# Two-layer mixer: top-k attention, relative-bias attention and mLSTM branches

A Trainium2 kernel in raw Bass, and a series of changes to it. Each change is traced through the code, then its result is given.

The kernel runs two layers over 512 tokens of width 1024. PE, ACT and DVE walk the same Python list `SEQUENCE`, and each issues its own part of each step. For an attention item, PE writes scores into one of two `ps_s` banks, DVE masks them into a slot of `prob` and finds the row maximum, and ACT applies `Exp` in place. PE then transposes the slot into `ps_t`, ACT copies that to `prob_t`, and PE multiplies by the values into `ps_o`, which DVE normalises once per group. Counting semaphores such as `score_full`, `max_ready`, `prob_ready`, `turn_full`, `turn_free`, `out_full` and `out_free` order the engines, and `link` makes DVE wait for its own earlier instruction.

## The inputs

The reference program's inputs, by name, type and shape:

~~~text
x: float32 [1, 512, 1024]
norm_g: float32 [2, 1024]
w_in: float32 [2, 1024, 9292]
b_in: float32 [2, 9292]
f_bias: float32 [2, 4]
conv_w: float32 [2, 4, 1024]
conv_b: float32 [2, 1024]
rel_bias: float32 [2, 8, 257]
c_norm_w: float32 [2, 512]
w_branch: float32 [2, 3, 512, 1024]
w_out: float32 [2, 1024, 1024]
final_g: float32 [1024]
~~~

## The kernel

This version passes the check below. Parts that the changes do not touch are left out, as marked.

~~~python
from contextlib import ExitStack
import concourse.bass as bass
from concourse import mybir
F32 = mybir.dt.float32
F32R = mybir.dt.float32r
BF16 = mybir.dt.bfloat16
ALU = mybir.AluOpType
ACT = mybir.ActivationFunctionType
P = 128
DEPTH, SEQ, D = 2, 512, 1024
NT = SEQ // P
DC = D // P
HEADS, HD = 8, 64
IDX_HEADS = 4
TOPK = 128
CH = 4
BR = 4
EPS = 1e-6
NEG = -1.0e30
INADMISSIBLE = -1.0e38
TAKEN = -3.0e38
U_IQ, U_IK, U_SMALL, U_AK, U_AV, U_AQ = 0, 2, 3, 4, 5, 6
U_BQ, U_BK, U_BV, U_CQ, U_CK, U_CV, U_AZ, U_BZ, U_CO, U_CZ = 10, 14, 18, 22, 26, 30, 34, 38, 42, 46
PROJ = 50
MIX = DC * 6
UNITS = PROJ + MIX + DC
U_OUT = PROJ + MIX
PASSES = 3 * DC
XG_UNITS = 3
FREE = 1
SLOTS = 2
RAW = 4
PIECE = 2
RAW_USES = [(UNITS - s + RAW - 1) // RAW for s in range(RAW)]
C_GATE, C_NORM, C_CONVB, C_CONVW, C_CNORM, C_FBIAS, PCOLS = PROJ, 74, 82, 90, 122, 126, 128
K_ID, K_CHUNK, K_CAUSAL, K_COS, K_SIN, KCOLS, K_SEL = 0, 128, 256, 384, 896, 1408, 1408
INDEX_AT = {11: 2, 15: 3}
CUT = ("cut", None)
ROUNDS = {8: 2, 9: 2, 10: 2, 11: 2, 12: 2, 13: 4, 14: 4, 15: 4, 16: 4}
STACK_AT = {}
for n, step in ((2, ("aq_hi", 1)), (4, ("aq_lo", 1)), (9, ("aq_hi", 2)), (11, ("aq_lo", 2)), (17, ("aq_hi", 3)), (19, ("aq_lo", 3)),
                (25, ("bq_hi", 0)), (26, ("bk_hi", 0)), (27, ("bq_lo", 0)), (28, ("bk_lo", 0))):
    STACK_AT[n] = [step]
for h in range(1, HEADS):
    for n, kind in ((28, "bq_hi"), (29, "bk_hi"), (29, "bq_lo"), (30, "bk_lo")):
        STACK_AT.setdefault(n + 4 * h, []).append((kind, h))
def schedule():
    seq = []
    flying = []
    def push(n):
        seq.append(CUT)
        if n is not None:
            seq.append(("scores", n))
        flying.append(n)
        mlstm = any(m is not None and m >= 64 for m in flying[-4:])
        for back, kind in ((1, "exp"), (2, "turn_p"), (3, "values")) if mlstm else ((2, "exp"), (3, "turn_p"), (4, "values")):
            if len(flying) >= back and flying[-back] is not None:
                seq.append((kind, flying[-back]))
    def flush():
        for _ in range(3):
            push(None)
        flying.clear()
    def units(a, b):
        seq.extend(("unit", u) for u in range(a, b))
    def index(t):
        for h in range(IDX_HEADS):
            seq.extend((CUT, ("index", (t, h))))
    def topk(t, a=0, b=TOPK // 8):
        seq.append(("topk", (t, a, b)))
# ... lines 70 to 196 left out
    return seq + [step for g in groups for step in g]
SEQUENCE = schedule()
def order(*kinds):
    steps = [s for s in SEQUENCE if s[0] in kinds]
    return {s: n for n, s in enumerate(steps)}, len(steps)
SCORE_USE, SCORE_USES = order("index", "scores")
SCORE_STEPS = sorted(SCORE_USE, key=SCORE_USE.get)
def by_mask(step):
    return step[0] == "scores" and step[1] < 64
def freed(l, use):
    own = [u for u in range(use % 2, SCORE_USES, 2) if not by_mask(SCORE_STEPS[u])]
    return l * len(own) + sum(u <= use for u in own)
SPARE_USE, SPARE_USES = order("turn_iw", "turn_v", "z_a", "z_b", "z_c", "turn_c", "out_gate")
SPARE_USES += 2
ITEMS = 80
GROUPS = 24
ROPE, ROPES = order("rope")
STACK_HI, STACKS = order("iq_hi", "ik_hi", "ak_hi", "aq_hi", "bq_hi", "bk_hi")
STACK_LO, _ = order("iq_lo", "ik_lo", "ak_lo", "aq_lo", "bq_lo", "bk_lo")
DVE_STEPS = 259
def item(n):
    if n < 32:
        return "a", n % HEADS, n // HEADS
    if n < 64:
        return "b", (n - 32) // NT, n % NT
    return "c", (n - 64) // NT, n % NT
def group(n):
    return (n // 4, n % 4, 4) if n < 64 else (n // 2 - 16, n % 2, 2)
def evacs(l, n):
    return l * (PROJ - 1) + (n + 1 if n < U_SMALL else n)
def build(nc, x_in, w_full, w_mix, params_in, rel_in, gains_in, consts_in, out, x_kept):
    ctx = ExitStack()
    with ctx:
        cursor = [(nc.sbuf_base + 63) // 64 * 64]
        def at(name, shape, dt, offset):
            return nc.alloc_sbuf_tensor_at(name, shape, dt, offset=offset)
        def region(size):
            a = cursor[0]
            cursor[0] += (size + 31) // 32 * 32
            assert cursor[0] <= nc.sbuf_usable_end, cursor[0]
            return a
        def sb(name, shape, dt=F32):
            size = mybir.dt.size(dt)
            for s in shape[1:]:
                size *= s
            return at(name, shape, dt, region(size))
        ROW = SEQ * 4
# ... lines 244 to 287 left out
        MASK_AT = {1: 0, 2: 256, 3: 640}
# ... lines 289 to 291 left out
        rel = at("rel", [P, 2, SEQ], F32, r5 + 1152 * 4 + 2 * ROW)
        SUM_AT = [0, 512, 896, 1152]
        decay = at("decay", [CH, 1280], F32, r5)
        run_max = at("run_max", [CH, SEQ], F32, r5 + 1280 * 4)
        assert 1280 * 4 + ROW <= 1152 * 4 + 2 * ROW
        consts = sb("consts", [P, KCOLS])
        ones = sb("ones", [P, SEQ])
        ident_b = sb("ident_b", [P, P], BF16)
        causal_b = sb("causal_b", [P, P], BF16)
        par_next = sb("par_next", [P, PCOLS])
        par = sb("par", [P, PCOLS])
        par_half = sb("par_half", [P, PCOLS])
        par_eighth = sb("par_eighth", [P, PCOLS])
        gains = sb("gains", [P, (DEPTH + 1) * DC])
        prob = sb("prob", [P, 3, SEQ])
        prob_t = sb("prob_t", [P, 2, SEQ])
        turn = sb("turn", [P, SEQ])
        norm = sb("norm", [P, SEQ])
        log1p = source = norm[0:CH, :]
        sel_r = sb("sel_r", [P, CH * P], F32R)
        decay_r = sb("decay_r", [P, 1280], F32R)
# ... lines 313 to 332 left out
        def psum(name):
            return ctx.enter_context(nc.psum_tensor(name, [P, SEQ], F32))
# ... lines 335 to 339 left out
        def sem(name):
            return ctx.enter_context(nc.semaphore(name))
# ... lines 342 to 371 left out
        held = {"pe": sem("pe_held"), "dve": sem("dve_held"), "pool": sem("pool_held")}
        def hold(eng, name):
            eng.sem_inc(held[name], 1)
        block = ctx.enter_context(nc.Block())
        @block.sync
        def _(sp):
            sp.dma_start(ident, consts_in[:, K_ID:K_ID + P]).then_inc(consts_in_s[0], 16)
            for c in range(0, DC, 2):
                sp.dma_start(stage[:, :, c * P:(c + 2) * P], x_in[:, c * P:(c + 2) * P].rearrange("(t p) d -> p t d", p=P))\
# ... lines 381 to 383 left out
            def load(l, u, slot, source, nk, back=RAW):
                sp.wait_ge(split_full, l * UNITS + u + (RAW + 1 - back))
                sp.dma_start(w_raw[:, slot, 0:nk, :], source).then_inc(raw_full[slot], 16)
            def full(n):
                return w_full[bass.ds(n, 1), :, :].rearrange("a p (k c) -> (a p) k c", c=P)
# ... lines 389 to 425 left out
            def split(l, u, slot, raw, nk):
                pool.wait_ge(w_hi_done, l * UNITS + u + 1)
                for k in range(0, nk, PIECE):
                    part = slice(k, k + PIECE)
                    last = pool.tensor_tensor(w_lo[:, slot, part, :], w_raw[:, raw, part, :], w_hi[:, slot, part, :].bitcast(F32),
                                              ALU.subtract)
                last.then_inc(split_full, 1)
# ... lines 433 to 450 left out
        def _(pe):
# ... lines 452 to 462 left out
            pe.wait_ge(const_ready, 3)
            pe.transpose(spare[:, 0:P], ident, ident).then_inc(acc_full, SLOTS)
            def product(l, u, slot, uses, hi, lo, nk, first=0, to=PASSES, per_chunk=None):
                if first == 0:
                    pe.wait_ge(w_hi_done, l * UNITS + u + 1)
                    pe.wait_ge(acc_free[slot], l * (UNITS // 2) + uses + FREE)
                for i in range(first, min(to, 3 * nk)):
                    if i == 2 * nk:
# ... lines 471 to 478 left out
            def use_spare(l, step):
                pe.wait_ge(spare_free, l * SPARE_USES + SPARE_USE[step] + 2 + FREE)
            def norm_sum(n):
                pe.wait_ge(spare_free, n * SPARE_USES + FREE)
                pe.wait_ge(sq_ready, n + 1)
                for t in range(NT):
                    last = pe.matmul(spare[:, t:t + 1], norm[:, t * P:(t + 1) * P], ones[:, 0:1], start=True, stop=True)
                last.then_inc(spare_full, 1)
            def norm_spread(n):
                pe.wait_ge(spread_ready, n + 1)
                pe.matmul(spare[:, :], ones[:, 0:P], turn[:, :], start=True, stop=True).then_inc(spare_full, 1)
            def scores_bank(l, step):
                use = SCORE_USE[step]
                was, of = (use - 2, l) if use >= 2 else (use - 2 + SCORE_USES, l - 1)
                if of >= 0 and by_mask(SCORE_STEPS[was]):
                    pe.wait_ge(max_ready, of * 64 + SCORE_STEPS[was][1] + 1)
                elif of >= 0:
                    pe.wait_ge(score_free[use % 2], freed(of, was) + FREE)
                return ps_s[use % 2]
            for l in range(DEPTH):
                for kind, n in SEQUENCE:
                    step = (kind, n)
                    if kind == "passes":
                        n, first, to = n
                        product(l, n, n % 2, n // 2, h_hi if n >= XG_UNITS else xg_hi, h_lo if n >= XG_UNITS else xg_lo, DC, first, to,
                                (lambda k: pe.wait_ge(xg_ready, l * DC + k + 1)) if n == 0 else
                                (lambda k: pe.wait_ge((h_even, h_odd)[k % 2], l * (DC // 2) + k // 2 + 1)) if n == XG_UNITS else None)
                    elif kind == "norm_sum":
                        norm_sum(l)
# ... lines 508 to 531 left out
                    elif kind == "scores":
# ... lines 533 to 547 left out
                        else:
# ... lines 549 to 553 left out
                            pe.matmul(bank[:, t * P:w], ident_b[:, :], causal_b[:, :], start=False, stop=True).then_inc(score_full, 1)
                            pe.wait_ge(turn_free[n % 2], l * (ITEMS // 2) + n // 2 + FREE)
                            pe.wait_ge(conv_done, l * 2 * CH + 2 * CH)
                            for s in range(t + 1):
                                last = pe.matmul(ps_t[n % 2][:, s * P:(s + 1) * P], ck[:, h, s * P:(s + 1) * P],
                                                 cq[:, h, t * P:w], start=True, stop=True)
                            last.then_inc(turn_full, 1)
                    elif kind == "turn_p":
                        branch, h, t = item(n)
                        if branch != "c":
                            pe.wait_ge(turn_free[n % 2], l * (ITEMS // 2) + n // 2 + FREE)
                            pe.wait_ge(prob_ready, l * ITEMS + n + 1)
                            for s in range(t + 1):
                                last = pe.transpose(ps_t[n % 2][:, s * P:(s + 1) * P], prob[:, n % 3, s * P:(s + 1) * P], ident)
                            last.then_inc(turn_full, 1)
                    elif kind == "values":
                        branch, h, t = item(n)
                        pe.wait_ge(turn_free[n % 2], l * (ITEMS // 2) + n // 2 + 1 + FREE)
                        g, place, size = group(n)
                        if place == 0:
                            pe.wait_ge(out_free, l * GROUPS + g + FREE)
                        if branch != "c":
                            pe.wait_ge(spare_free, l * SPARE_USES + SPARE_USE[("turn_v", U_AV if branch == "a" else U_CQ - 1)] + 3 + FREE)
                            v, f = (av, h // BR * HD) if branch == "a" else (bv, h * HD)
                            for s in range(t + 1):
                                last = pe.matmul(ps_o[:, place * HD:(place + 1) * HD], prob_t[:, n % 2, s * P:(s + 1) * P],
                                                 v[:, s, f:f + HD], start=(s == 0), stop=(s == t))
                        else:
                            pe.wait_ge(spare_free, l * SPARE_USES + SPARE_USE[("turn_v", U_AZ - 1)] + 3 + FREE)
                            pe.wait_ge(ones_col, l + 1)
                            for s in range(t + 1):
                                last = pe.matmul(ps_o[:, place * 2 * P:place * 2 * P + P + 1], prob_t[:, n % 2, s * P:(s + 1) * P],
                                                 cv[:, s, h, :], start=(s == 0), stop=(s == t))
                        last.then_inc(out_full, 1)
                    elif kind in ("z_a", "z_b", "z_c"):
                        use_spare(l, step)
                        if kind == "z_c":
                            pe.wait_ge(normed, l * CH + n + 1)
                        else:
                            pe.wait_ge(out_free, l * GROUPS + (8 if kind == "z_a" else 16) + FREE)
                        for t in range(NT):
                            last = pe.transpose(spare[:, t * P:(t + 1) * P], att[kind[2]][:, t, n * P:(n + 1) * P], ident)
# ... lines 596 to 617 left out
                product(l, U_OUT, 0, U_OUT // 2, merged_hi, merged_lo, DC, per_chunk=
                        lambda k: pe.wait_ge(mix_ready, l * DC + (k + 1 + FREE)))
                product(l, U_OUT + 1, 1, U_OUT // 2, merged_hi, merged_lo, DC)
                with pe.Fori(1, DC // 2) as i:
# ... lines 622 to 634 left out
        def _(act):
# ... lines 636 to 649 left out
            def high_part(l, first, uses, b, nk=DC):
                raw, slot = b % RAW, b % SLOTS
                act.wait_ge(raw_full[raw], (l * RAW_USES[raw] + uses + (b // RAW + 1)) * 16)
                act.wait_ge(acc_full, l * UNITS + first + (b + 1))
                act.activation(w_hi[:, slot, 0:nk, :], w_raw[:, raw, 0:nk, :], ACT.Copy).then_inc(w_hi_done, 1)
            for l in range(DEPTH):
# ... lines 656 to 660 left out
                def z_tile(zn, which):
                    return ((z_tanh[:, :], z[:, :]) if zn < 8 or zn % 2 == 0 else (prob[:, 0, :], prob[:, 1, :]))[which]
# ... lines 663 to 713 left out
                for kind, n in SEQUENCE:
# ... lines 715 to 719 left out
                    elif kind == "norm_sum":
# ... lines 721 to 723 left out
                        act.activation(par[:, :], par_next[:, :], ACT.Copy).then_inc(par_done, 1)
                        act.activation(par_half[:, :], par_next[:, :], ACT.Copy, scale=0.5).then_inc(par_done, 1)
                        act.activation(par_eighth[:, :], par_next[:, :], ACT.Copy, scale=HD ** -0.5).then_inc(par_done, 1)
                        act.wait_ge(par_done, l * 3 + 3 + FREE)
                    elif kind == "h":
                        act.wait_ge(hf_ready, l * DC + n + 1)
# ... lines 730 to 748 left out
                    elif kind == "ak_hi":
                        act.wait_ge(roped, l * ROPES + ROPE[("rope", U_AK)] + 1)
                        act.wait_ge(score_full, l * SCORE_USES + SCORE_USE[("index", (NT - 1, IDX_HEADS - 1))] + 1)
                        for kv in range(2):
                            for p in (0, HD):
                                last = act.activation(ak_s[p:p + HD, kv, 0, :], ak[kv * HD:(kv + 1) * HD, :], ACT.Copy)
                        last.then_inc(stack_hi, 1)
                    elif kind == "aq_hi":
                        act.wait_ge(roped, l * ROPES + ROPES)
                        if n >= 2:
                            act.wait_ge(score_full, l * SCORE_USES + SCORE_USE[("scores", (n - 1) * HEADS - 1)] + 1)
                        for p in (0, HD):
                            g = p // HD * BR
                            last = act.activation(aq_s[p:p + HD, n % 2, g:g + BR, :], aq[p:p + HD, :, n * P:(n + 1) * P], ACT.Copy)
                        last.then_inc(stack_hi, 1)
                    elif kind == "bq_hi":
                        act.wait_ge(evac, evacs(l, U_BV - 1))
                        done = 23 if n == 0 else 27 + 4 * n
                        act.wait_ge(score_full, l * SCORE_USES + SCORE_USE[("scores", done)] + 1)
                        b = n % 2 * HD
                        act.activation(bq_s[n % 2][b:b + HD, :], bq[b:b + HD, n // 2, :], ACT.Copy).then_inc(stack_hi, 1)
# ... lines 770 to 774 left out
                    elif kind == "conv_gate":
                        act.wait_ge(conv_sum, l * 8 + n + 1)
                        act.activation(z_tanh[:, :], turn[:, :], ACT.Tanh, scale=0.5).then_inc(conv_tanh, 1)
                    elif kind == "index":
                        t, h = n
                        use = SCORE_USE[step]
                        act.wait_ge(score_full, l * SCORE_USES + use + 1)
                        if (t, h) > (1, 1):
                            act.wait_ge(score_part, l * 12 + (t - 1) * 4 + h - 1)
                        act.activation(prob[:, h % 2, 0:(t + 1) * P], ps_s[use % 2][:, 0:(t + 1) * P], ACT.Relu)\
                           .then_inc(score_free[use % 2], 1)
                    elif kind == "rel_bias":
                        if n >= 2:
                            act.wait_ge(max_ready, l * 64 + 32 + 4 * (n - 1))
                        act.dma_start(rel[:, n % 2, :], rel_in[bass.ds(l * HEADS + n, 1), :, :].rearrange("a p k -> (a p) k"))\
                           .then_inc(rel_in_s[n % 2], 16)
                    elif kind == "exp":
                        branch, h, t = item(n)
                        if branch != "c":
                            act.wait_ge(max_ready, l * 64 + n + 1)
                            act.activation(prob[:, n % 3, 0:(t + 1) * P], prob[:, n % 3, 0:(t + 1) * P], ACT.Exp,
                                           bias=neg_max[:, n % 4:n % 4 + 1], scale=-1.0,
                                           accum_out=row_sum[:, n % 8:n % 8 + 1]).then_inc(prob_ready, 1)
                        else:
                            use = SCORE_USE[("scores", n)]
                            act.wait_ge(score_full, l * SCORE_USES + use + 1)
                            if n < 67:
                                act.wait_ge(turn_full, l * ITEMS + n - 2)
                            else:
                                act.wait_ge(turn_free[(n - 3) % 2], l * (ITEMS // 2) + (n - 3) // 2 + 1 + FREE)
                            if n == 64:
                                act.wait_ge(spare_free, l * SPARE_USES + SPARE_USE[("turn_c", 0)] + 3 + FREE)
                            for s in range(t + 1):
                                last = act.activation(prob[:, n % 3, s * P:(s + 1) * P], ps_s[use % 2][:, s * P:(s + 1) * P],
                                                      ACT.Exp, bias=source_t[:, s, h:h + 1])
                            last.then_inc(prob_ready, 1)
                            act.wait_ge(prob_ready, l * ITEMS + n + 1)
                            act.sem_inc(score_free[use % 2], 1)
                    elif kind == "turn_p":
                        branch, h, t = item(n)
                        if branch != "c":
                            act.wait_ge(turn_full, l * ITEMS + n + 1)
                            if n >= 2:
                                act.wait_ge(out_full, l * ITEMS + n - 1)
                            act.activation(prob_t[:, n % 2, 0:(t + 1) * P], ps_t[n % 2][:, 0:(t + 1) * P], ACT.Copy)\
                               .then_inc(turn_free[n % 2], 1)
                    elif kind == "y_split":
                        act.wait_ge(gated_ready, l * 12 + n + 1)
                        act.activation((ya_hi, yb_hi, yc_hi)[n // BR][:, n % BR, :], gated[:, :], ACT.Copy).then_inc(y_hi_ready, 1)
                    elif step == ("rows", 0):
                        act.wait_ge(neg_abs, l + 1)
                        act.activation(log1p, log1p, ACT.Exp).then_inc(log_ready, 1)
                        act.wait_ge(log_ready, l * 2 + 1)
                        act.activation(log1p, log1p, ACT.Ln, bias=ones[0:CH, 0:1]).then_inc(log_ready, 1)
                    elif kind == "row_parts":
                        act.wait_ge(rows_ready, l + 1)
                        act.activation(decay_r[0:CH, :], decay[:, :], ACT.Copy).then_inc(rows_hi, 1)
                        act.activation(run_max[:, :], run_max[:, :], ACT.Exp, scale=-1.0).then_inc(floor_ready, 1)
                    elif kind == "deviation":
                        act.wait_ge(var_ready, l + 1)
                        act.activation(dev[:, :, :], dev[:, :, :], ACT.Sqrt).then_inc(dev_ready, 1)
                act.wait_ge(y_ready, l * 12 + 12)
                with act.Fori(0, DC // 2) as i:
                    for j in range(2):
                        for b in range(3):
                            act.wait_ge(acc_full, l * UNITS + i * 12 + (PROJ + 6 * j + b + SLOTS + 1))
                            if b == 0:
                                act.wait_ge(mix_f, l * DC + i * 2 + (j + FREE))
                            act.activation(prob[:, b, :], acc[b % 2][:, :], ACT.Tanh,
                                           bias=par_half[:, bass.ds(i * 2 + (C_GATE + DC * b + j), 1)], scale=0.5).then_inc(gate_ready, 1)
                            act.wait_ge(gate_ready, l * 24 + i * 6 + (3 * j + b + 1))
                            act.sem_inc(acc_free[b % 2], 1)
                            high_part(l, i * 12, i * 3, PROJ + 6 * j + b + 2, DC if b == 0 else BR)
                        high_part(l, i * 12, i * 3, PROJ + 6 * j + 5, BR)
                        high_part(l, i * 12, i * 3, PROJ + 6 * j + 6)
                        act.wait_ge(mix_f, l * DC + i * 2 + (j + 1 + FREE))
                        act.activation(merged_hi[:, bass.ds(i * 2 + j, 1), :], gated[:, :].rearrange("p (a n) -> p a n", a=1), ACT.Copy,
                                       scale=0.5).then_inc(mix_hi, 1)
                        high_part(l, i * 12, i * 3, PROJ + 6 * j + 7)
                act.activation(tok[:, 0:1], ones[:, 0:1], ACT.Sqrt)
# ... lines 855 to 862 left out
            for c in range(DC // 2, DC):
                act.activation(xT[:, c, :], xT[:, c, :], ACT.Copy, scale=gains[:, DEPTH * DC + c:DEPTH * DC + c + 1]).then_inc(post_f[1], 1)
                if c == DC - 3:
                    act.wait_ge(mean_ready, DEPTH + 1)
# ... lines 867 to 873 left out
        def _(dve):
            count = [0]
            def link(ins):
                count[0] += 1
                ins.then_inc(chain, 1)
                dve.wait_ge(chain, base[0] + count[0])
# ... lines 880 to 894 left out
            PRE = count[0]
            count[0] = 0
            def norm_mean(n):
                dve.wait_ge(spare_full, n * SPARE_USES + 1)
                dve.tensor_scalar(tok[:, :], spare[:, 0:NT], 1.0 / D, EPS, ALU.mult, ALU.add).then_inc(mean_ready, 1)
            def norm_factor(n):
                dve.wait_ge(std_ready, n + 1)
                dve.reciprocal(tok[:, :], tok[:, :]).then_inc(tok_ready, 1)
                dve.wait_ge(tok_ready, n + 1)
            def norms(n):
                norm_mean(n)
                norm_factor(n)
                dve.tensor_tensor(turn[:, :].rearrange("p (t q) -> p t q", t=NT), ident.unsqueeze(1).broadcast_to([P, NT, P]),
                                  tok[:, :].unsqueeze(2).broadcast_to([P, NT, P]), ALU.mult).then_inc(spread_ready, 1)
                dve.sem_inc(spare_free, 1)
                dve.wait_ge(spare_full, n * SPARE_USES + 2)
            for l in range(DEPTH):
                base[0] = l * DVE_STEPS + PRE
                count[0] = 0
                def h_lo_part(c):
                    dve.wait_ge(h_hi_ready, l * DC + c + 1)
                    dve.tensor_tensor(h_lo[:, c, :], pad[:, 0, 3:3 + SEQ], h_hi[:, c, :].bitcast(F32), ALU.subtract).then_inc(h_even, 1)
# ... lines 917 to 919 left out
                for kind, n in SEQUENCE:
                    step = (kind, n)
                    if kind == "norm_sum":
                        norms(l)
                        dve.wait_ge(par_done, l * 3 + 1 + FREE)
                    elif kind == "h":
                        if n >= 2:
# ... lines 927 to 931 left out
                    elif kind == "unit" and n == U_SMALL:
                        dve.wait_ge(acc_full, l * UNITS + n + (SLOTS + 1))
                        src = acc[n % 2]
                        dve.wait_ge(par_done, l * 3 + 3 + FREE)
                        dve.tensor_scalar(i_row[:, :], src[32:32 + CH, :], par[32:32 + CH, n:n + 1], None, ALU.add)
                        dve.tensor_scalar(f_row[:, :], src[64:64 + CH, :], par[64:64 + CH, n:n + 1],
# ... lines 938 to 946 left out
                    elif kind == "rope":
# ... lines 948 to 950 left out
                            link(dve.tensor_tensor(t, t, spare[:, :], ALU.mult))
                            link(dve.tensor_scalar(t, t, par[:, n:n + 1], None, ALU.add))
                            if n == XG_UNITS - 1:
                                dve.wait_ge(hf_ready, l * DC + DC)
                                dve.sem_inc(spare_free, 1)
                        swap = [i + 8 if i < 8 else i - 8 if i < 16 else i for i in range(32)]
                        link(dve.stream_shuffle(turn[:, :], t, swap))
                        link(dve.tensor_tensor(turn[:, :], turn[:, :], sin, ALU.mult))
                        link(dve.tensor_tensor(t, t, cos, ALU.mult))
                        dve.tensor_tensor(t, t, turn[:, :], ALU.add).then_inc(roped, 1)
                        dve.wait_ge(roped, l * ROPES + ROPE[step] + 1)
                    elif kind == "index":
                        t, h = n
                        use = SCORE_USE[step]
                        w = (t + 1) * P
                        dve.wait_ge(score_free[use % 2], freed(l, use) + FREE)
                        dst = score[:, t % 2, 0:w]
                        if h == 0:
                            dve.tensor_scalar(dst, prob[:, h % 2, 0:w], iw[:, t, h:h + 1], None, ALU.mult).then_inc(score_part, 1)
                        else:
                            dve.scalar_tensor_tensor(dst, prob[:, h % 2, 0:w], iw[:, t, h:h + 1], dst, ALU.mult, ALU.add)\
                               .then_inc(score_part, 1)
# ... lines 973 to 1010 left out
                                                     bk_s[n % 2][0][p:p + HD, :].bitcast(F32), ALU.subtract)
                        last.then_inc(stack_ready, 1)
                    elif kind == "topk":
                        t, a, b = n
                        s = score[:, t % 2, 0:(t + 1) * P]
                        for _ in range(a, b):
                            link(dve.max(top8[:, :], s))
                            link(dve.match_replace(s, top8[:, :], s, TAKEN))
                        if b == TOPK // 8:
                            link(dve.tensor_scalar(key_mask[:, MASK_AT[t]:MASK_AT[t] + (t + 1) * P], s,
                                                   0.5 * (TAKEN + INADMISSIBLE), NEG, ALU.is_gt, ALU.mult))
                    elif kind == "conv":
                        n, part = n
                        dve.wait_ge(evac, evacs(l, U_CQ + n))
# ... lines 1025 to 1038 left out
                    elif kind == "scores":
                        branch, h, t = item(n)
                        use = SCORE_USE[step]
                        w = (t + 1) * P
                        if branch != "c":
                            dve.wait_ge(score_full, l * SCORE_USES + use + 1)
                            if branch == "b":
                                if t == 0:
                                    dve.wait_ge(rel_in_s[h % 2], l * 64 + 16 * (h // 2 + 1))
                                mask = rel[:, h % 2, SEQ - w:SEQ]
                            else:
                                mask = key_mask[:, MASK_AT[t]:MASK_AT[t] + w] if t else consts[:, K_CHUNK:K_CHUNK + P]
                            dve.tensor_tensor_reduce(out=prob[:, n % 3, 0:w], in0=ps_s[use % 2][:, 0:w], in1=mask, scale=-1.0,
                                                     scalar=3.0e38, op0=ALU.add, op1=ALU.min,
                                                     accum_out=neg_max[:, n % 4:n % 4 + 1]).then_inc(max_ready, 1)
                    elif kind == "turn_p":
                        branch, h, t = item(n)
                        if branch == "c":
                            dve.wait_ge(turn_full, l * ITEMS + n + 1)
                            dve.wait_ge(prob_ready, l * ITEMS + n + 1)
                            dve.wait_ge(out_full, l * ITEMS + n - 1)
                            w = (t + 1) * P
                            dve.scalar_tensor_tensor(prob_t[:, n % 2, 0:w], ps_t[n % 2][:, 0:w], 0.25 * P ** -0.5, prob[:, n % 3, 0:w],
                                                     ALU.mult, ALU.mult).then_inc(turn_free[n % 2], 1)
                    elif kind == "values":
                        branch, h, t = item(n)
                        g, place, size = group(n)
                        if place < size - 1:
                            continue
                        dve.wait_ge(out_full, l * ITEMS + n + 1)
                        if branch != "c":
                            o = n % 8 - 3
                            link(dve.reciprocal(row_inv[:, :], row_sum[:, o:o + 4]))
                            dst = (att["a"][:, t, (h - 3) * HD:(h + 1) * HD].rearrange("p (g d) -> p g d", g=4) if branch == "a"
                                   else att["b"][:, :, h * HD:(h + 1) * HD])
                            dve.tensor_tensor(dst, ps_o[:, 0:4 * HD].rearrange("p (g d) -> p g d", g=4),
                                              row_inv[:, :].unsqueeze(2).broadcast_to([P, 4, HD]), ALU.mult).then_inc(out_free, 1)
                        else:
                            pair = ps_o[:, :].rearrange("p (g c) -> p g c", g=2)
# ... lines 1078 to 1082 left out
                            dve.tensor_tensor(att["c"][:, t - 1:t + 1, h * P:(h + 1) * P], pair[:, :, 0:P],
                                              inv.broadcast_to([P, 2, P]), ALU.mult).then_inc(out_free, 1)
                    elif kind in ("z_a", "z_b", "z_c"):
                        zn = "abc".index(kind[2]) * BR + n
# ... lines 1087 to 1099 left out
                    elif step == ("rows", 0):
                        dve.scalar_tensor_tensor(log1p, f_row[:, :], -1.0, f_row[:, :], ALU.mult, ALU.min).then_inc(neg_abs, 1)
                    elif step == ("rows", 1):
                        dve.wait_ge(log_ready, l * 2 + 2)
                        link(dve.scalar_tensor_tensor(f_row[:, :], f_row[:, :], 0.0, log1p, ALU.min, ALU.subtract))
                        link(dve.tensor_tensor_scan(run_max[:, :], f_row[:, :], i_row[:, :], 0.0, ALU.add, ALU.max))
                    elif kind == "rows":
                        s = n - 2
                        w = SEQ - s * P
                        link(dve.tensor_tensor_scan(decay[:, SUM_AT[s]:SUM_AT[s] + w], ones[0:CH, 0:w], f_row[:, s * P:SEQ], 0.0,
                                                    ALU.mult, ALU.add))
                        link(dve.tensor_tensor(source[:, s * P:(s + 1) * P], i_row[:, s * P:(s + 1) * P],
                                               decay[:, SUM_AT[s]:SUM_AT[s] + P], ALU.subtract))
                        link(dve.tensor_tensor(decay[:, SUM_AT[s]:SUM_AT[s] + w], decay[:, SUM_AT[s]:SUM_AT[s] + w],
                                               run_max[:, s * P:SEQ], ALU.subtract))
                        if s == NT - 1:
# ... lines 1116 to 1125 left out
                    elif kind == "out_gate":
                        dve.wait_ge(spare_full, l * SPARE_USES + SPARE_USE[step] + 3)
                        y = att["c"][:, :, n * P:(n + 1) * P]
                        dve.scalar_tensor_tensor(y, spare[:, :].rearrange("p (t q) -> p t q", t=NT), 1.0, y, ALU.add, ALU.mult)\
                           .then_inc(og_used, 1)
                        dve.wait_ge(og_used, l * CH + n + 1)
                        dve.sem_inc(spare_free, 1)
                        for t in range(NT):
                            link(dve.bn_stats(stats[:, t, :], y[:, t, :]))
                            link(dve.bn_aggr(moments[:, t, n, :], stats[:, t, :]))
                    elif kind == "deviation":
                        dve.tensor_scalar(dev[:, :, :], moments[:, :, :, 1], 4.0 * EPS, None, ALU.add).then_inc(var_ready, 1)
                        dve.wait_ge(dev_ready, l + 1)
                        link(dve.reciprocal(dev[:, :, :], dev[:, :, :]))
                        for h in range(CH):
                            for t in range(NT):
# ... lines 1142 to 1146 left out
                with dve.Fori(0, DC) as j:
                    for b in range(3):
                        dve.wait_ge(acc_full, l * UNITS + j * 6 + (PROJ + 3 + b + SLOTS + 1))
                        dve.wait_ge(gate_ready, l * 24 + j * 3 + (b + 1))
                        if b == 0:
                            dve.wait_ge(mix_ready, l * DC + j + FREE)
                        dve.scalar_tensor_tensor((gated, z, z)[b][:, :], prob[:, b, :], 1.0, acc[(3 + b) % 2][:, :], ALU.add, ALU.mult)\
                           .then_inc(chain_mix, 1)
# ... lines 1155 to 1167 left out
                def x_update(c, chunk, slot):
                    xc, part = xT[:, chunk, :], "p (a n) -> p a n"
                    dve.wait_ge(acc_full, l * UNITS + c + (U_OUT + SLOTS + 1))
                    dve.tensor_tensor(xc, xc, acc[slot][:, :].rearrange(part, a=1), ALU.add).then_inc(x_step, 1)
                    dve.wait_ge(x_step, l * DC + c + (DC + 1))
                    dve.sem_inc(acc_free[slot], 1)
                    dve.tensor_tensor(turn[:, :].rearrange(part, a=1), xc, xc, ALU.mult).then_inc(chain_out, 1)
                    dve.wait_ge(chain_out, l * (2 * DC + 1) + c * 2 + 2)
                    dve.tensor_tensor(norm[:, :], norm[:, :], turn[:, :], ALU.add).then_inc(chain_out, 1)
                    dve.wait_ge(chain_out, l * (2 * DC + 1) + c * 2 + 3)
                def xg_low(c, chunk, gain):
                    dve.wait_ge(xg_hi_done, l * DC + c + (DC + 1))
                    dve.scalar_tensor_tensor(xg_lo[:, chunk, :], xT[:, chunk, :], gain, xg_hi[:, chunk, :].bitcast(F32),
                                             ALU.mult, ALU.subtract).then_inc(xg_ready, 1)
# ... lines 1182 to 1195 left out
            for t in range(NT):
                dve.wait_ge(post_t, 2 * t + 1)
                dve.tensor_scalar(stage[:, t, 0:SEQ], (ps_s, ps_t)[t % 2][0][:, :], tok[:, t:t + 1], None, ALU.mult).then_inc(post_x[0], 1)
def kernel(**inputs):
    import numpy as np
# ... lines 1201 to 1206 left out
    def cols(start):
        return np.arange(start, start + P)
# ... lines 1209 to 1218 left out
    def take(m, c):
        padded = np.concatenate([m, np.zeros(m.shape[:-1] + (1,), f32)], axis=-1)
        return padded[..., c]
    def unit(m, c):
        t = take(m, c)
        return t.reshape(DEPTH, -1, P, P).transpose(0, 2, 1, 3).reshape(DEPTH, P, -1)
# ... lines 1225 to 1228 left out
    def chunks(m):
        return m.reshape(DEPTH, -1, P).transpose(0, 2, 1)
# ... lines 1231 to 1256 left out
    args = [nc.dram_tensor(k, v.shape, mybir.dt.from_np(v.dtype), kind="ExternalInput").ap() for k, v in arrays.items()]
    out = nc.dram_tensor("out", (SEQ, D), F32, kind="ExternalOutput").ap()
    x_kept = nc.dram_tensor("x_kept", (P, DC * SEQ), F32, kind="Internal").ap()
# ... lines 1260 to 1263 left out
~~~

## The check

Each version is built for the chip and then run in the instruction-level simulator with its race detector on. The run must end, and the outputs must be finite and agree with the reference within bounds. A version can fail by a data race (a PSUM bank conflict among them), a semaphore race, a deadlock, NaN or inf, wrong values, a read of memory that it has not written, or a refusal by the build. The simulator fills memory that was never written with NaN and refuses most reads of bytes that still belong to an earlier tile.

## Change 1, to the kernel above

~~~diff
--- before.py
+++ after.py
@@ -34,9 +34,9 @@
 RAW_USES = [(UNITS - s + RAW - 1) // RAW for s in range(RAW)]
 C_GATE, C_NORM, C_CONVB, C_CONVW, C_CNORM, C_FBIAS, PCOLS = PROJ, 74, 82, 90, 122, 126, 128
 K_ID, K_CHUNK, K_CAUSAL, K_COS, K_SIN, KCOLS, K_SEL = 0, 128, 256, 384, 896, 1408, 1408
-INDEX_AT = {11: 2, 15: 3}
+INDEX_AT = {12: 2, 14: 3}
 CUT = ("cut", None)
-ROUNDS = {8: 2, 9: 2, 10: 2, 11: 2, 12: 2, 13: 4, 14: 4, 15: 4, 16: 4}
+ROUNDS = {8: 4, 9: 4, 10: 4, 11: 4, 12: 2, 13: 2, 14: 2, 15: 2, 16: 2}
 STACK_AT = {}
 for n, step in ((2, ("aq_hi", 1)), (4, ("aq_lo", 1)), (9, ("aq_hi", 2)), (11, ("aq_lo", 2)), (17, ("aq_hi", 3)), (19, ("aq_lo", 3)),
                 (25, ("bq_hi", 0)), (26, ("bk_hi", 0)), (27, ("bq_lo", 0)), (28, ("bk_lo", 0))):
@@ -52,12 +52,12 @@
         if n is not None:
             seq.append(("scores", n))
         flying.append(n)
-        mlstm = any(m is not None and m >= 64 for m in flying[-4:])
-        for back, kind in ((1, "exp"), (2, "turn_p"), (3, "values")) if mlstm else ((2, "exp"), (3, "turn_p"), (4, "values")):
+        mlstm = any(m is not None and m >= 64 for m in flying[-5:])
+        for back, kind in ((1, "exp"), (2, "turn_p"), (3, "values")) if mlstm else ((2, "exp"), (4, "turn_p"), (5, "values")):
             if len(flying) >= back and flying[-back] is not None:
                 seq.append((kind, flying[-back]))
     def flush():
-        for _ in range(3):
+        for _ in range(4):
             push(None)
         flying.clear()
     def units(a, b):
~~~

The change moves `turn_p` and `values` one push later for the attention branches, lengthens `flush` to four pushes, and rearranges `INDEX_AT` and `ROUNDS`. Two things are to be checked: whether PE has finished transposing item n-3 out of `prob[:, n % 3]` before DVE's `scores` step overwrites that slot, and whether every `topk` round follows its `index` steps and precedes the `scores` that read its `key_mask`.

For attention items `push(n)` now appends `scores` n, `exp` n-1, `turn_p` n-3 and `values` n-4, in that order. Take item 3. PE issues `scores` 3, which raises `score_full`, and only afterwards comes to `turn_p` 0, whose transpose reads `prob[:, n % 3, s * P:(s + 1) * P]`, slot 0. DVE's `scores` step for item 3 waits on `score_full` at `l * SCORE_USES + use + 1` and then writes `prob[:, n % 3, 0:w]`, slot 0 again. That count is raised by a matmul that stands before the transpose on PE, so it says nothing about the transpose's read. DVE can put item 3's negated scores over item 0's probabilities before PE has read them, and a chip would transpose wrong data too.

`ROUNDS` totals 26 before and after. The `topk` instructions, the `key_mask` write and its read in `scores` all run on DVE, so no order between engines is at stake there. The overwrite of slot 0 stands wherever the rounds fall: with DVE waiting only for `score_full`, three slots cannot serve a `turn_p` that follows the third next `scores`.

Verdict: it fails with a data race.

Result: the version failed with a data race.

~~~text
RaceCondition: Single-core race (core 0)
WRITE(prob_105) without proper synchronization with prior op READ(prob_105) which is PE instruction #530, but this WRITE is only synchronized with PE instructions through #529.
Prior Instruction I-1782 :  PE Matmult wait:S[prob_ready]>=1 out=[dt.float32@ps_t0_set:[[512, 128], [1, 128]]] in=[dt.float32@consts_96_set:[[1408, 128], [1, 128]], dt.float32@prob_105_set:[[1536, 128], [1, 128]]] start_tensor_calc=True stop_tensor_calc=True is_transpose=True tile_size=(128, 128) tile_position=(0, 0)  update:S[turn_full]++1
[cut]
~~~

## Change 2, to the kernel above

This one passes the check and is taken as given; a later change starts from it.

~~~diff
--- before.py
+++ after.py
@@ -12,6 +12,7 @@
 DC = D // P
 HEADS, HD = 8, 64
 IDX_HEADS = 4
+PROBS = 4
 TOPK = 128
 CH = 4
 BR = 4
@@ -52,12 +53,12 @@
         if n is not None:
             seq.append(("scores", n))
         flying.append(n)
-        mlstm = any(m is not None and m >= 64 for m in flying[-4:])
-        for back, kind in ((1, "exp"), (2, "turn_p"), (3, "values")) if mlstm else ((2, "exp"), (3, "turn_p"), (4, "values")):
+        mlstm = any(m is not None and m >= 64 for m in flying[-5:])
+        for back, kind in ((1, "exp"), (2, "turn_p"), (3, "values")) if mlstm else ((2, "exp"), (4, "turn_p"), (5, "values")):
             if len(flying) >= back and flying[-back] is not None:
                 seq.append((kind, flying[-back]))
     def flush():
-        for _ in range(3):
+        for _ in range(4):
             push(None)
         flying.clear()
     def units(a, b):
@@ -295,7 +296,7 @@
         run_max = at("run_max", [CH, SEQ], F32, r5 + 1280 * 4)
         assert 1280 * 4 + ROW <= 1152 * 4 + 2 * ROW
         consts = sb("consts", [P, KCOLS])
-        ones = sb("ones", [P, SEQ])
+        ones = sb("ones", [P, P])
         ident_b = sb("ident_b", [P, P], BF16)
         causal_b = sb("causal_b", [P, P], BF16)
         par_next = sb("par_next", [P, PCOLS])
@@ -303,7 +304,7 @@
         par_half = sb("par_half", [P, PCOLS])
         par_eighth = sb("par_eighth", [P, PCOLS])
         gains = sb("gains", [P, (DEPTH + 1) * DC])
-        prob = sb("prob", [P, 3, SEQ])
+        prob = sb("prob", [P, PROBS, SEQ])
         prob_t = sb("prob_t", [P, 2, SEQ])
         turn = sb("turn", [P, SEQ])
         norm = sb("norm", [P, SEQ])
@@ -564,7 +565,7 @@
                             pe.wait_ge(turn_free[n % 2], l * (ITEMS // 2) + n // 2 + FREE)
                             pe.wait_ge(prob_ready, l * ITEMS + n + 1)
                             for s in range(t + 1):
-                                last = pe.transpose(ps_t[n % 2][:, s * P:(s + 1) * P], prob[:, n % 3, s * P:(s + 1) * P], ident)
+                                last = pe.transpose(ps_t[n % 2][:, s * P:(s + 1) * P], prob[:, n % PROBS, s * P:(s + 1) * P], ident)
                             last.then_inc(turn_full, 1)
                     elif kind == "values":
                         branch, h, t = item(n)
@@ -792,20 +793,20 @@
                         branch, h, t = item(n)
                         if branch != "c":
                             act.wait_ge(max_ready, l * 64 + n + 1)
-                            act.activation(prob[:, n % 3, 0:(t + 1) * P], prob[:, n % 3, 0:(t + 1) * P], ACT.Exp,
+                            act.activation(prob[:, n % PROBS, 0:(t + 1) * P], prob[:, n % PROBS, 0:(t + 1) * P], ACT.Exp,
                                            bias=neg_max[:, n % 4:n % 4 + 1], scale=-1.0,
                                            accum_out=row_sum[:, n % 8:n % 8 + 1]).then_inc(prob_ready, 1)
                         else:
                             use = SCORE_USE[("scores", n)]
                             act.wait_ge(score_full, l * SCORE_USES + use + 1)
-                            if n < 67:
-                                act.wait_ge(turn_full, l * ITEMS + n - 2)
+                            if n < 64 + PROBS:
+                                act.wait_ge(turn_full, l * ITEMS + n - PROBS + 1)
                             else:
-                                act.wait_ge(turn_free[(n - 3) % 2], l * (ITEMS // 2) + (n - 3) // 2 + 1 + FREE)
+                                act.wait_ge(turn_free[(n - PROBS) % 2], l * (ITEMS // 2) + (n - PROBS) // 2 + 1 + FREE)
                             if n == 64:
                                 act.wait_ge(spare_free, l * SPARE_USES + SPARE_USE[("turn_c", 0)] + 3 + FREE)
                             for s in range(t + 1):
-                                last = act.activation(prob[:, n % 3, s * P:(s + 1) * P], ps_s[use % 2][:, s * P:(s + 1) * P],
+                                last = act.activation(prob[:, n % PROBS, s * P:(s + 1) * P], ps_s[use % 2][:, s * P:(s + 1) * P],
                                                       ACT.Exp, bias=source_t[:, s, h:h + 1])
                             last.then_inc(prob_ready, 1)
                             act.wait_ge(prob_ready, l * ITEMS + n + 1)
@@ -1048,7 +1049,7 @@
                                 mask = rel[:, h % 2, SEQ - w:SEQ]
                             else:
                                 mask = key_mask[:, MASK_AT[t]:MASK_AT[t] + w] if t else consts[:, K_CHUNK:K_CHUNK + P]
-                            dve.tensor_tensor_reduce(out=prob[:, n % 3, 0:w], in0=ps_s[use % 2][:, 0:w], in1=mask, scale=-1.0,
+                            dve.tensor_tensor_reduce(out=prob[:, n % PROBS, 0:w], in0=ps_s[use % 2][:, 0:w], in1=mask, scale=-1.0,
                                                      scalar=3.0e38, op0=ALU.add, op1=ALU.min,
                                                      accum_out=neg_max[:, n % 4:n % 4 + 1]).then_inc(max_ready, 1)
                     elif kind == "turn_p":
@@ -1058,14 +1059,15 @@
                             dve.wait_ge(prob_ready, l * ITEMS + n + 1)
                             dve.wait_ge(out_full, l * ITEMS + n - 1)
                             w = (t + 1) * P
-                            dve.scalar_tensor_tensor(prob_t[:, n % 2, 0:w], ps_t[n % 2][:, 0:w], 0.25 * P ** -0.5, prob[:, n % 3, 0:w],
+                            dve.scalar_tensor_tensor(prob_t[:, n % 2, 0:w], ps_t[n % 2][:, 0:w], 0.25 * P ** -0.5, prob[:, n % PROBS, 0:w],
                                                      ALU.mult, ALU.mult).then_inc(turn_free[n % 2], 1)
                     elif kind == "values":
                         branch, h, t = item(n)
+                        dve.wait_ge(out_full, l * ITEMS + n + 1)
                         g, place, size = group(n)
                         if place < size - 1:
                             continue
-                        dve.wait_ge(out_full, l * ITEMS + n + 1)
+                        dve.wait_ge(out_free, l * GROUPS + g + FREE)
                         if branch != "c":
                             o = n % 8 - 3
                             link(dve.reciprocal(row_inv[:, :], row_sum[:, o:o + 4]))
@@ -1106,7 +1108,7 @@
                     elif kind == "rows":
                         s = n - 2
                         w = SEQ - s * P
-                        link(dve.tensor_tensor_scan(decay[:, SUM_AT[s]:SUM_AT[s] + w], ones[0:CH, 0:w], f_row[:, s * P:SEQ], 0.0,
+                        link(dve.tensor_tensor_scan(decay[:, SUM_AT[s]:SUM_AT[s] + w], ones[0:CH, 0:1].broadcast_to([CH, w]), f_row[:, s * P:SEQ], 0.0,
                                                     ALU.mult, ALU.add))
                         link(dve.tensor_tensor(source[:, s * P:(s + 1) * P], i_row[:, s * P:(s + 1) * P],
                                                decay[:, SUM_AT[s]:SUM_AT[s] + P], ALU.subtract))
~~~

## Change 3, on top of change 2

~~~diff
--- before.py
+++ after.py
@@ -1063,11 +1063,10 @@
                                                      ALU.mult, ALU.mult).then_inc(turn_free[n % 2], 1)
                     elif kind == "values":
                         branch, h, t = item(n)
-                        dve.wait_ge(out_full, l * ITEMS + n + 1)
                         g, place, size = group(n)
                         if place < size - 1:
                             continue
-                        dve.wait_ge(out_free, l * GROUPS + g + FREE)
+                        dve.wait_ge(out_full, l * ITEMS + n + 1)
                         if branch != "c":
                             o = n % 8 - 3
                             link(dve.reciprocal(row_inv[:, :], row_sum[:, o:o + 4]))
~~~

The change makes DVE wait on `out_full` in `values` only at a group's last item again, and drops its `out_free` wait there. Two things are to be checked: whether the `out_full` wait at the last item covers every `ps_o` and `row_sum` value that the group reads, and whether reuse of the four `prob` slots is ordered by `score_full` without the removed waits.

PE raises `out_full` once per item, on the last matmul of its `values` step, and items follow one another in order. At a group's last item n, the count `l * ITEMS + n + 1` needs every item up to n, so all four attention parts of `ps_o`, or both mLSTM parts, are written. `row_sum` for an item is the `accum_out` of the `Exp` that raises `prob_ready`. PE's `turn_p` waits for that, ACT's copy waits for the transpose, and `values` waits for the copy, so the four columns at `o` are complete too. PE waits on `out_free` at `place == 0`, before it overwrites `ps_o`. Through `out_full`, that wait also puts the previous group's read of `row_inv` before the new `reciprocal`.

For `prob`, push n-1 issues `turn_p` n-4 on PE and push n issues `scores` n behind it. TensorE matmuls complete in program order, so `score_full` for n follows the transpose that read slot `n % PROBS`. Neither `out_full` nor `out_free` enters that chain, and DVE's overwrite stays ordered.

Verdict: it passes the check.

Result: the version passed the check.

## Change 4, on top of change 3

~~~diff
--- before.py
+++ after.py
@@ -1015,7 +1015,9 @@
                         t, a, b = n
                         s = score[:, t % 2, 0:(t + 1) * P]
                         for _ in range(a, b):
+                            hold(dve, "dve")
                             link(dve.max(top8[:, :], s))
+                            hold(dve, "dve")
                             link(dve.match_replace(s, top8[:, :], s, TAKEN))
                         if b == TOPK // 8:
                             link(dve.tensor_scalar(key_mask[:, MASK_AT[t]:MASK_AT[t] + (t + 1) * P], s,
@@ -1043,6 +1045,8 @@
                         w = (t + 1) * P
                         if branch != "c":
                             dve.wait_ge(score_full, l * SCORE_USES + use + 1)
+                            if n >= PROBS:
+                                dve.wait_ge(turn_full, l * ITEMS + n - PROBS + 1)
                             if branch == "b":
                                 if t == 0:
                                     dve.wait_ge(rel_in_s[h % 2], l * 64 + 16 * (h // 2 + 1))
~~~

The change adds `hold` calls around the `topk` instructions and a `turn_full` wait in DVE's `scores` from item `PROBS` on. Two things are to be checked: whether PE can reach the `turn_p` of item n-4 without needing the `scores` result that DVE is holding back, and whether the extra increments of `held["dve"]` leave every other wait and the `chain` count unaffected.

The new line waits for `turn_full` at `l * ITEMS + n - PROBS + 1`, which is n-3 within the layer: the transposes of items 0 to n-4. In the version it starts from, push n-1 places `turn_p` n-4 on PE and push n places `scores` n after it. DVE has already waited for `score_full` of item n, and the Trainium skill's TensorE page says that MATMULs, transposes among them, complete in program order. The count has thus been reached. `turn_p` n-4 itself needs `prob_ready` for item n-4, fed by DVE's `scores` n-4, four items earlier in DVE's list. It also needs ACT's copy of item n-6. Neither depends on `scores` n.

`hold` is `eng.sem_inc(held[name], 1)`, here on the semaphore named `dve_held`, on which no printed line waits. `link` counts in `count[0]`, increments `chain`, and waits for `base[0] + count[0]`. `hold` touches neither, so `max` and `match_replace` still add two chain steps per round and `DVE_STEPS` fits as a base. `max_ready`, `score_full` and `turn_full` are other semaphores and keep their counts.

Verdict: it passes the check.

Result: the version passed the check.

## Change 5, on top of change 3

~~~diff
--- before.py
+++ after.py
@@ -964,7 +964,7 @@
                         t, h = n
                         use = SCORE_USE[step]
                         w = (t + 1) * P
-                        dve.wait_ge(score_free[use % 2], freed(l, use) + FREE)
+                        dve.wait_ge(score_free[use % 2], l * (SCORE_USES // 2) + use // 2 + 1 + FREE)
                         dst = score[:, t % 2, 0:w]
                         if h == 0:
                             dve.tensor_scalar(dst, prob[:, h % 2, 0:w], iw[:, t, h:h + 1], None, ALU.mult).then_inc(score_part, 1)
~~~

The change replaces `freed(l, use)` in DVE's `index` wait on `score_free` by a count of all uses of the bank. Two things are to be checked: whether `score_free[use % 2]` receives enough increments to reach the new count at every `index` step, and whether passing that wait implies that ACT's Relu has written the `prob[:, h % 2]` being read.

`SCORE_USES` is 12 `index` steps plus 80 items, 92, so the new threshold rises by 46 per layer and bank. ACT increments `score_free` in `index`, 12 times, and in the mLSTM `exp`, 16 times: 28 per layer over both banks. The 64 attention items free their bank through `max_ready`, which is why `freed` leaves out every `by_mask` use. In layer 1 an `index` step needs at least 46 + 0 + 1 + `FREE`, which is 48. Even with all 28 of layer 0 and all 12 of layer 1 on one bank, `FREE` included, the count stops at 41.

The increment rides on the Relu that writes `prob[:, h % 2]`, so the wait would protect the read, but it never ends. In layer 1 DVE stops at `index` (1, 0), before its `tensor_scalar` can raise `score_part` above the 12 of layer 0. ACT does the Relus for (1, 0) and (1, 1), then at (1, 2) waits for `score_part` at 12 + 2 - 1 = 13. That thirteenth increment belongs to DVE's (1, 0), which waits for ACT's `score_free`. The circle is closed, and PE and Pool run dry behind ACT.

Verdict: it deadlocks.

Result: the version deadlocked.

~~~text
DeadlockException: Deadlock detected!
simulate(): machine quiescent with 11 timeline(s) still parked — deadlock:
  Core 0: ACT waits for DVE, DVE waits for ACT.
  The program has branches, so an instruction said to be still to come may never run.
  Core 0: ACT is stuck at I-8608 (Activation, kernel.py:785): score_part (Sem141) is 12 and must be >= 13. DVE I-11225 (TensorScalarPtr, kernel.py:970) would add 1, but DVE is stuck at it; 11 more instructions would add to it.
  Core 0: DVE is stuck at I-11225 (TensorScalarPtr, kernel.py:970): score_free0 (Sem143) is 16 and must be >= 48. ACT I-8608 (Activation, kernel.py:785) would add 1, but ACT is stuck at it; 12 more instructions would add to it.
[cut]
~~~

## Change 6, to the kernel above

~~~diff
--- before.py
+++ after.py
@@ -1014,7 +1014,9 @@
                         t, a, b = n
                         s = score[:, t % 2, 0:(t + 1) * P]
                         for _ in range(a, b):
+                            hold(dve, "dve")
                             link(dve.max(top8[:, :], s))
+                            hold(dve, "dve")
                             link(dve.match_replace(s, top8[:, :], s, TAKEN))
                         if b == TOPK // 8:
                             link(dve.tensor_scalar(key_mask[:, MASK_AT[t]:MASK_AT[t] + (t + 1) * P], s,
@@ -1042,12 +1044,15 @@
                         w = (t + 1) * P
                         if branch != "c":
                             dve.wait_ge(score_full, l * SCORE_USES + use + 1)
+                            if n >= 3:
+                                dve.wait_ge(turn_full, l * ITEMS + n - 2)
                             if branch == "b":
                                 if t == 0:
                                     dve.wait_ge(rel_in_s[h % 2], l * 64 + 16 * (h // 2 + 1))
                                 mask = rel[:, h % 2, SEQ - w:SEQ]
                             else:
                                 mask = key_mask[:, MASK_AT[t]:MASK_AT[t] + w] if t else consts[:, K_CHUNK:K_CHUNK + P]
+                            hold(dve, "dve")
                             dve.tensor_tensor_reduce(out=prob[:, n % 3, 0:w], in0=ps_s[use % 2][:, 0:w], in1=mask, scale=-1.0,
                                                      scalar=3.0e38, op0=ALU.add, op1=ALU.min,
                                                      accum_out=neg_max[:, n % 4:n % 4 + 1]).then_inc(max_ready, 1)
~~~

The change adds `hold` calls before `max`, `match_replace` and `tensor_tensor_reduce`, and a `turn_full` wait in DVE's `scores` from item 3 on. Two things are to be checked: whether PE can finish `turn_p` of item n-3 while DVE waits in `scores` of item n, and whether the extra increments of `held["dve"]` disturb no other wait and no `chain` count.

In this schedule push n-1 issues `scores` n-1, `turn_p` n-3 and `values` n-4 on PE, and push n issues `scores` n after them. The new wait asks for `turn_full` at n-2 within the layer, that is the transposes of items 0 to n-3. DVE has by then passed `score_full` for item n, and the Trainium skill's TensorE page states that MATMULs, which include transposes, complete in program order. So the count is already there. PE reaches `turn_p` n-3 with `prob_ready` from ACT's `exp` n-3, fed by DVE's `scores` n-3, and with `turn_free` from ACT's copy of item n-5. None of these waits for `scores` n, so no circle forms.

`hold` increments `held["dve"]`, the semaphore named `dve_held`, on which no printed line waits. `link` advances `count[0]` and `chain`, and `hold` touches neither, so each `topk` round still contributes two chain steps and `base[0]` still starts at `l * DVE_STEPS + PRE`. In `scores` the `hold` stands before `tensor_tensor_reduce`, whose `.then_inc(max_ready, 1)` is unchanged, so ACT's wait at `l * 64 + n + 1` keeps its meaning.

Verdict: it passes the check.

Result: the version passed the check.
